# A change to a kernel

A Trainium2 kernel in raw Bass. Each change is traced through the code before it is run; then its result is given, and at the end why.

## The inputs

From the reference program:

~~~python
D_MODEL = 1024
BATCH = 1
SEQ = 256
DEPTH = 2
N_MIXERS = 2
WINDOWS = (128, 512, 2048)
DILATIONS = (1, 4, 16)
N_GROUPS = len(WINDOWS)
N_HEADS = 16
HEAD_DIM = D_MODEL // N_HEADS
ROPE_THETA = 10000.0
POOL_SIZES = (2, 4, 8, 16)
N_POOL_GROUPS = len(POOL_SIZES)
POOL_CH = D_MODEL // N_POOL_GROUPS
D_FF = ((8 * D_MODEL // 3 + 255) // 256) * 256
N_EXPERTS = 8
TOP_K = 2
D_FF_EXPERT = 7 * D_MODEL // 2
MOE_BLOCK = 256
RMS_EPS = 1e-6
MASK_VALUE = -1e30
kernel_name = 'hybrid_dilated_attn_pool_moe_trunk'
_drawn_inputs = setup_inputs
def setup_inputs(seed: int = 0) -> dict:
    key = jax.random.key(seed)
    ks = jax.random.split(key, 16)
    n_even = (DEPTH + 1) // 2
    n_odd = DEPTH // 2
    f32 = jnp.float32
    def nrm(k, shape, fan_in):
        return jax.random.normal(k, shape, f32) * (fan_in ** -0.5)
    def gain(k, shape):
        return 1.0 + 0.1 * jax.random.normal(k, shape, f32)
    return {
        'x': jax.random.normal(ks[0], (BATCH, SEQ, D_MODEL), f32),
        'mix_norm': gain(ks[1], (DEPTH, D_MODEL)),
        'ffn_norm': gain(ks[2], (DEPTH, D_MODEL)),
        'attn_w_qkv': nrm(ks[3], (n_even, D_MODEL, N_GROUPS * 3 * D_MODEL), D_MODEL),
        'attn_w_o': nrm(ks[4], (n_even, D_MODEL, D_MODEL), D_MODEL),
        'pool_w': nrm(ks[5], (n_odd, N_POOL_GROUPS, POOL_CH, POOL_CH), POOL_CH),
        'pool_scale': gain(ks[6], (n_odd, D_MODEL)),
        'dense_w_gate': nrm(ks[7], (n_even, D_MODEL, D_FF), D_MODEL),
        'dense_w_up': nrm(ks[8], (n_even, D_MODEL, D_FF), D_MODEL),
        'dense_w_down': nrm(ks[9], (n_even, D_FF, D_MODEL), D_FF),
        'moe_router': nrm(ks[10], (n_odd, D_MODEL, N_EXPERTS), D_MODEL),
        'moe_w_gate': nrm(ks[11], (n_odd, N_EXPERTS, D_MODEL, D_FF_EXPERT), D_MODEL),
        'moe_w_up': nrm(ks[12], (n_odd, N_EXPERTS, D_MODEL, D_FF_EXPERT), D_MODEL),
        'moe_w_down': nrm(ks[13], (n_odd, N_EXPERTS, D_FF_EXPERT, D_MODEL), D_FF_EXPERT),
        'final_norm': gain(ks[14], (D_MODEL,)),
    }
def setup_inputs(seed=0):
    import zlib
    import numpy as np
    out = dict(_drawn_inputs(seed))
    spreads = {}
    factors = {}
    for name, (base, spread) in spreads.items():
        noise = np.random.default_rng([zlib.crc32(name.encode()), seed]).standard_normal(out[name].shape)
        drawn = base * np.exp(spread * noise) if base else spread * noise
        out[name] = __import__('jax').numpy.asarray(drawn.astype(out[name].dtype))
    for name, factor in factors.items():
        out[name] = (out[name] * factor).astype(out[name].dtype)
    return out
~~~

## The kernel

This version passes the check below. Parts that the changes do not touch are left out, as marked.

~~~python
from contextlib import ExitStack
import concourse.bass as bass
from concourse import mybir
ALU = mybir.AluOpType
ACT = mybir.ActivationFunctionType
AX = mybir.AxisListType
F32 = mybir.dt.float32
F32R = mybir.dt.float32r
I32 = mybir.dt.int32
U32 = mybir.dt.uint32
P = 128
SEQ = 256
TT = SEQ // P
D = 1024
KD = D // P
# ... lines 16 to 23 left out
N_FB = D_FF // FB
E = 8
D_FFE = 3584
EB = 512
N_EB = D_FFE // EB
POOL_SIZES = (2, 4, 8, 16)
PG = len(POOL_SIZES)
# ... lines 31 to 34 left out
UNIT = 2048
RAW = 4
RING = 11
SPLIT = 3
N_QKV = QUARTERS * GROUPS * 3
U_WO = N_QKV
U_DENSE = U_WO + QUARTERS
U_POOL = U_DENSE + 3 * N_FB
U_MOE = U_POOL + 1
UE = 6 * N_EB
# ... lines 45 to 86 left out
ORDER += [("turn out", 0), ("scores", 12), ("piece", 0), ("piece", 1), ("turn out", 1), ("piece", 2),
          ("split", U_WO + 2), ("turn", 12), ("scores", 13), ("piece", 3), ("turn out", 2),
          ("values", 12), ("piece", 4), ("split", U_WO + 3), ("turn", 13), ("scores", 14), ("piece", 5),
          ("values", 13), ("piece", 6), ("turn", 14), ("scores", 15), ("piece", 7), ("values", 14), ("piece", 8),
          ("turn", 15), ("piece", 9), ("values", 15), ("piece", 10), ("turn out", 3), ("piece", 11),
# ... lines 92 to 101 stand in the diff
    with ctx:
        def sb(name, shape, dt=F32, scope=ctx):
            return scope.enter_context(nc.sbuf_tensor(name, shape, dt))
        def sem(name):
            return ctx.enter_context(nc.semaphore(name))
        raw = sb("raw", [P, RAW, UNIT])
        w_hi = sb("w_hi", [P, SPLIT, UNIT], F32R)
        w_lo = sb("w_lo", [P, SPLIT, UNIT], F32R)
        a_hi = sb("a_hi", [P, KD * SEQ], F32R)
        a_lo = sb("a_lo", [P, KD * SEQ], F32R)
        x = sb("x", [P, TT, D])
        twin = ExitStack()
        hn = sb("hn", [P, TT, D], F32, twin)
        twin.close()
        hn_hi = sb("hn_hi", [P, TT, D], F32R)
        rows = sb("rows", [P, 3, D])
        gain_col = sb("gain_col", [P, 4, KD])
        ident = sb("ident", [P, P])
        iota = sb("iota", [P, SEQ])
        upto = sb("upto", [P, TT, SEQ], F32R)
# ... lines 122 to 126 left out
        slot1 = sb("slot1", [P, TT, E])
        sel_r = sb("sel_r", [P, TT, E], F32R)
# ... lines 129 to 158 left out
        poolmat = sb("poolmat", [P, PG, TT, SEQ], F32R, early)
        hT = sb("hT", [P, KD, SEQ], F32, early)
        early.close()
        raw_late = sb("raw_late", [P, 3, UNIT])
# ... lines 163 to 169 stand in the diff
        h = sb("h", [P, EB])
        hT_hi = sb("hT_hi", [P, 4, P], F32R)
        hT_lo = sb("hT_lo", [P, 4, P], F32R)
        pick = sb("pick", [P, TT, P], F32R)
        place = sb("place", [P, SEQ], F32R)
        picked = rows[:, 0, :]
        token_f32 = sb("token_f32", [P, TT, 2])
        slot_info = sb("slot_info", [P, TT, E, 4], F32R)
        row_of = sb("row_of", [P, 1], U32)
# ... lines 179 to 184 stand in the diff
            if b < N_EB - 1:
                return hT_hi, hT_lo
# ... lines 187 to 191 left out
        ps = [ctx.enter_context(nc.psum_tensor(f"bank{n}", [P, 512], F32)) for n in range(8)]
# ... lines 193 to 200 left out
        hi_ready, lo_ready, unit_used = sem("hi_ready"), sem("lo_ready"), sem("unit_used")
        ss_ready, var_ready, std_ready = sem("ss_ready"), sem("var_ready"), sem("std_ready")
        ss1_ready = sem("ss1_ready")
        rstd_ready, hn_ready = sem("rstd_ready"), sem("hn_ready")
# ... lines 205 to 209 left out
        bias_ready, exp_ready = sem("bias_ready"), sem("exp_ready")
        eT_tr, eT_ready, pv_ready = sem("eT_tr"), sem("eT_ready"), sem("pv_ready")
# ... lines 212 to 225 stand in the diff
        overs_summed, routed, tie_ready = sem("overs_summed"), sem("routed"), sem("tie_ready")
        pick_ready, gather_ready = sem("pick_ready"), sem("gather_ready")
        xg_hi_ready, xg_lo_ready = sem("xg_hi_ready"), sem("xg_lo_ready")
        silu_ready, h_ready, htr_ready = sem("silu_ready"), sem("h_ready"), sem("htr_ready")
        hT_hi_ready, hT_lo_ready = sem("hT_hi_ready"), sem("hT_lo_ready")
        place_tr, place_ready = sem("place_tr"), sem("place_ready")
        y_hi_ready, y_lo_ready = sem("y_hi_ready"), sem("y_lo_ready")
        y_scaled, kept_ready, scattered, x_back = sem("y_scaled"), sem("kept_ready"), sem("scattered"), sem("x_back")
        info_hi_ready, scatter_done = sem("info_hi_ready"), sem("scatter_done")
# ... lines 235 to 237 left out
        scatter_ready, x_added, out_stored = sem("scatter_ready"), sem("x_added"), sem("out_stored")
# ... lines 239 to 248 left out
        def home(u, i=0):
            if u < U_MOE:
                return raw[:, u % RAW, :], raw_landed[u % RAW], 16 * (u // RAW + 1)
            e, j = divmod(u - U_MOE, UE)
            before, uses = ring_uses(j)
            slot = EXPERT_SLOT[j]
            return ring[slot], ring_landed[slot], 16 * (before + 1 + uses * e) + 16 * uses * i
        def split_hi(act, u, i=0):
            where, landed, value = home(u, i)
            act.wait_ge(landed, value)
            if u >= SPLIT:
                act.wait_ge(unit_used, u + 1 - SPLIT + UE * i)
            nc.scalar.activation(w_hi[:, u % SPLIT, :], where, ACT.Copy).then_inc(hi_ready, 1)
        def split_lo(dve, u, i=0):
            dve.wait_ge(hi_ready, u + 1 + UE * i)
            nc.vector.tensor_tensor(w_lo[:, u % SPLIT, :], home(u, i)[0],
                                    w_hi[:, u % SPLIT, :].bitcast(F32), ALU.subtract).then_inc(lo_ready, 1)
# ... lines 266 to 288 left out
        def gathers_before(g):
            return 0 if isinstance(g, int) and g == 0 else g - E + 1
        def placed_before(i):
            return i - E + 1
        def rstd(m, t):
            return stat[:, m, 6 + t:7 + t]
# ... lines 295 to 304 left out
        def _(sp):
# ... lines 306 to 311 left out
            for n, landed in ((0, unit0_landed), (1, raw_landed[0])):
                half = slice(n * UNIT // 2, (n + 1) * UNIT // 2)
                sp.dma_start(raw[:, 0, half], units[0][:, half]).then_inc(landed, 16)
            sp.dma_start(x[:, :, :], x_in.rearrange("(t p) d -> p t d", p=P)).then_inc(x_landed, 16)
            sp.dma_start(ident[:, :], ident_in).then_inc(ident_landed, 16)
            for dst, src in ((cos[:, :], cos_in), (sin[:, :], sin_in)):
                sp.dma_start(dst, src).then_inc(tables_landed, 16)
            load(unit_source(1), home(1))
            load(unit_source(2), home(2))
            sp.dma_start(mask[:, :, :], mask_in.rearrange("t p d -> p t d")).then_inc(mask_landed, 16)
            load(unit_source(3), home(3))
# ... lines 323 to 329 stand in the diff
                if u == 2 * RAW:
                    sp.wait_ge(tie_ready, MEMSETS)
                    for table in (hn_rows, sums):
                        for n in range(2):
                            sp.dma_start(table[EMPTY:EMPTY + P, n * EB:(n + 1) * EB], sg[:, :]).then_inc(empty_stored, 16)
                sp.wait_ge(lo_ready, u - RAW + 1)
                load(unit_source(u), home(u))
            sp.wait_ge(o_ready, N_STEP)
# ... lines 338 to 344 stand in the diff
                elif j >= RING:
                    sp.wait_ge(lo_ready, U_MOE + slot_before(j) + 1)
                elif j >= 3:
                    sp.wait_ge(lo_ready, U_MOE - RAW + j - 3 + 1)
                if j == RING - 1:
                    sp.wait_ge(hn_ready, TT)
                    sp.dma_start(hn_rows[0:SEQ, :].rearrange("(t p) d -> p t d", p=P), hn[:, :, :]).then_inc(rows_stored, 16)
                    sp.wait_ge(pool_added, PG * TT)
                    sp.dma_start(sums[0:SEQ, :].rearrange("(t p) d -> p t d", p=P), x[:, :, :]).then_inc(rows_stored, 16)
# ... lines 354 to 363 left out
            sp.wait_ge(routed, 1)
            more = sp.value_load(over_i[0:1, 0:1], min_val=0, max_val=1)
            def store_output():
                for t, ready in ((0, hn_ready), (1, out_ready)):
                    for n in range(2):
                        cols = slice(n * 512, (n + 1) * 512)
                        sp.wait_ge(ready, (TT if t == 0 else 0) + n + 1)
                        sp.dma_start(out[t * P:(t + 1) * P, cols], hn[:, t, cols]).then_inc(out_stored, 16)
                sp.wait_ge(out_stored, 16 * 2 * TT)
# ... lines 373 to 378 stand in the diff
        @block.gpsimd
        def _(pool):
# ... lines 381 to 387 left out
            for n in range(N_QKV * 2 // 3):
                pool.wait_ge(rope_read, n + 1)
                c, g, part = n // (2 * GROUPS), n // 2 % GROUPS, n % 2
                if c >= 2:
                    pool.wait_ge(scores_ready, 4 * (c - 1))
# ... lines 393 to 398 stand in the diff
            pool.dma_start(inv_count[:, :, :], inv_count_in.rearrange("(t p) g -> p t g", p=P)).then_inc(late_landed, 16)
            pool.dma_start(router_sb[:, :, :], router[0].rearrange("(k p) e -> p k e", p=P)).then_inc(late_landed, 16)
# ... lines 401 to 414 left out
        def _(act):
# ... lines 416 to 423 left out
            def split_turned(m, k):
                src = ps[4 + k // 2][:, k % 2 * SEQ:(k % 2 + 1) * SEQ]
# ... lines 426 to 543 left out
            for k in range(KD):
                act.wait_ge(tr_ready, 4 + k + 1)
                nc.scalar.activation(a_hi[:, k * SEQ:(k + 1) * SEQ], window_bank(k), ACT.Copy,
                                     scale=gain_col[:, 2, k:k + 1]).then_inc(a_hi_ready, 1)
            split_hi(act, U_MOE + 1)
            def turned_x(j):
                act.wait_ge(tr_ready, 12 + j + 1)
                nc.scalar.activation(hT[:, 2 * j:2 * j + 2, :], ps[4 + j][:, :].rearrange("p (k t) -> p k t", k=2),
                                     ACT.Copy).then_inc(hT_ready, 1)
            act.wait_ge(pool_added, 2 * TT)
            square(3, 0, 0, 0)
# ... lines 555 to 584 stand in the diff
                for j, (kind, b, half) in enumerate(MOE_SEQ):
                    if kind == "up" and half == 0:
                        act.wait_ge(unit_used, at + j)
                        act.wait_ge(h_ready, START + i * N_EB + b)
                        nc.scalar.activation(sg[:, :], ps[2 + b % 2][:, :], ACT.Silu).then_inc(silu_ready, 1)
                    if half == 1 and (kind == "gate" and b or kind == "down" and b == N_EB - 2):
                        d = b - 1 if kind == "gate" else b + 1
                        act.wait_ge(htr_ready, START + i * N_EB + d + 1)
# ... lines 593 to 605 left out
                for n in range(2):
# ... lines 607 to 612 left out
                    if by_rows and not last:
# ... lines 614 to 616 left out
                        nc.scalar.activation(y_rows[:, n * 512:(n + 1) * 512], ps[n][:, :], ACT.Copy,
                                             scale=slot_gate[:, 0:1]).then_inc(y_scaled, 1)
# ... lines 619 to 621 left out
                if not last and not by_rows:
                    gather(i + 1)
                    split_hi(act, U_MOE + UE + 2, i)
            def round_of_experts(first):
# ... lines 626 to 631 stand in the diff
                with act.Fori(0, E - 1) as e:
                    expert(e + first, False, first == 0)
# ... lines 634 to 640 left out
            def finish(first):
# ... lines 642 to 648 left out
                act.wait_ge(rstd_ready, 6)
                for n in range(2):
                    cols = slice(n * 512, (n + 1) * 512)
                    act.wait_ge(weighted_ready, n + 1)
                    nc.scalar.activation(hn[:, 1, cols], hn[:, 1, cols], ACT.Copy, scale=rstd(4, 1)).then_inc(out_ready, 1)
            more = round_of_experts(0)
# ... lines 655 to 660 stand in the diff
                round_of_experts(E)
                finish(E)
        @block.vector
        def _(dve):
# ... lines 665 to 669 left out
            def mean(m):
                dve.wait_ge(ss1_ready, m + 1)
                dve.wait_ge(ss_ready, m + 1)
                nc.vector.tensor_scalar(stat[:, m, 2:2 + TT], stat[:, m, 0:TT], 1.0 / D, EPS, ALU.mult, ALU.add)\
                    .then_inc(var_ready, 1)
            def invert(m):
# ... lines 676 to 685 stand in the diff
                        dve.wait_ge(a_hi_ready, before_these + k + 2)
                    cols = slice(k * SEQ, (k + 1) * SEQ)
                    nc.vector.scalar_tensor_tensor(a_lo[:, cols], ps[4 + k // 2][:, k % 2 * SEQ:(k % 2 + 1) * SEQ],
                                                   gain_col[:, m, k:k + 1], a_hi[:, cols].bitcast(F32),
                                                   ALU.mult, ALU.subtract).then_inc(a_lo_ready, 1)
            def split_all(m, before_these):
                split_turned(m, before_these, range(KD))
            def output_halves(c):
                dve.wait_ge(a_hi_ready, KD + c + 1)
# ... lines 695 to 733 left out
            for kind, n in ORDER:
# ... lines 735 to 737 left out
                if kind == "unit":
                    if not is_v(n):
# ... lines 740 to 745 left out
                        bank = ps[n % 2][:, :].rearrange("p (a t) -> p a t", a=2)
# ... lines 747 to 758 left out
                elif kind == "scores":
# ... lines 760 to 763 left out
                    for side in range(2):
# ... lines 765 to 768 left out
                        nc.vector.tensor_tensor_reduce(out=s_sb[:, side, :], in0=ps[3 + side][:, :], in1=mask[:, t, :],
                                                       scale=1.0, scalar=-3e38, op0=ALU.add, op1=ALU.max,
# ... lines 771 to 802 left out
            for s, (kind, b) in enumerate(DENSE_SEQ):
# ... lines 804 to 817 left out
                if (kind == "second" and b) or s == len(DENSE_SEQ) - 2:
# ... lines 819 to 821 left out
                    nc.vector.tensor_tensor(h_lo[:, :, :], dense_bank(d, 0).rearrange("p (k t) -> p k t", k=2),
                                            h_hi[:, :, :].bitcast(F32), ALU.subtract).then_inc(dlo_ready, 1)
                if s > 1 and U_DENSE + s + 2 < U_POOL:
                    split_lo(dve, U_DENSE + s + 2)
                for g in {5: (0,), 4: (1,), 3: (2, 3)}.get(len(DENSE_SEQ) - s, ()):
                    where, landed, value = home(U_POOL)
                    dve.wait_ge(landed, value)
                    dve.wait_ge(consts_landed, CONSTS)
                    part = where[:, g * 512:(g + 1) * 512].rearrange("p (k n) -> p k n", k=2)
                    scale = rows[:, 0, g * 256:(g + 1) * 256].unsqueeze(1).to_broadcast([P, 2, D // PG])
# ... lines 832 to 839 stand in the diff
                    dve.wait_ge(down_ready, 2 * t + n + 1)
                else:
                    dve.wait_ge(unit_used, U_POOL)
                cols = x[:, t, n * 512:(n + 1) * 512]
                nc.vector.tensor_tensor(cols, cols, ps[2 * t + n][:, :], ALU.add).then_inc(ffn_added, 1)
# ... lines 845 to 858 left out
            def turned_lo(k):
                dve.wait_ge(a_hi_ready, 2 * KD + QUARTERS + k + 1)
                cols = slice(k * SEQ, (k + 1) * SEQ)
                nc.vector.scalar_tensor_tensor(a_lo[:, cols], window_bank(k), gain_col[:, 2, k:k + 1], a_hi[:, cols].bitcast(F32),
                                               ALU.mult, ALU.subtract).then_inc(a_lo_ready, 1)
            def add_pooled(g, t):
                if (g, t) == (PG - 1, TT - 1):
                    dve.wait_ge(unit_used, U_POOL + 1)
                else:
                    dve.wait_ge(pooled, 2 * g + t + 1)
# ... lines 869 to 874 stand in the diff
            invert_tile(0)
# ... lines 876 to 889 left out
            turned_lo(6)
# ... lines 891 to 907 stand in the diff
                instruction.then_inc(route_step, 1)
                dve.wait_ge(route_step, steps[0])
            def normed_lo(t, n):
                cols = slice(n * 512, (n + 1) * 512)
                at = slice(t * D + n * 512, t * D + (n + 1) * 512)
                dve.wait_ge(hnsplit_hi, t + 1)
                nc.vector.tensor_tensor(a_lo[:, at], hn[:, t, cols], a_hi[:, at].bitcast(F32), ALU.subtract)\
# ... lines 915 to 921 stand in the diff
            chain(nc.vector.tensor_tensor(rank3[:, 1], rank3[:, 0], bar[:, :, :].unsqueeze(1).to_broadcast([P, TT, E, E]),
                                          ALU.is_gt))
            chain(nc.vector.tensor_reduce(rank, rank3[:, 1], AX.X, ALU.add))
            nc.vector.tensor_scalar(sel_r[:, :, :], rank, 2.0, None, ALU.is_lt).then_inc(sel_ready, 1)
# ... lines 926 to 935 stand in the diff
                chain(nc.vector.tensor_tensor(wt, ex, sel_r[:, :, :].bitcast(F32), ALU.mult))
                chain(nc.vector.tensor_reduce(rstat[:, 2:2 + TT], wt, AX.X, ALU.add))
                chain(nc.vector.reciprocal(rstat[:, 4:4 + TT], rstat[:, 2:2 + TT]))
                chain(nc.vector.tensor_tensor(gate_w[:, :, :], wt, rstat[:, 4:4 + TT].unsqueeze(2).to_broadcast([P, TT, E]),
                                              ALU.mult))
            def pick_slots(i, first):
                shift = 0 if first == 0 else P
                for t in range(TT):
# ... lines 944 to 960 stand in the diff
                cols = x[:, t, n * 512:(n + 1) * 512]
                nc.vector.scalar_tensor_tensor(cols, ps[bank][:, :], gate_w[:, t, bass.ds(i - first, 1)], cols,
                                               ALU.mult, ALU.add).then_inc(x_added, 1)
            def slots_known(i):
# ... lines 965 to 967 left out
                nc.vector.tensor_reduce(slot_gate[:, 1:2], ps[7][:, SEQ + 1:SEQ + 3], AX.X, ALU.add).then_inc(kept_ready, 1)
            def expert(i, first, last):
# ... lines 970 to 1008 left out
                for n in range(2):
                    dve.wait_ge(y_hi_ready, 2 * placed_before(i) + n + 1)
                    cols = slice(n * 512, (n + 1) * 512)
# ... lines 1012 to 1018 stand in the diff
                for q in range(len(SCATTER)):
                    add_scattered(i, first, q)
                    if q % 2 and not last:
                        split_lo(dve, U_MOE + UE + 3 + q // 2, i)
# ... lines 1023 to 1032 stand in the diff
                    for c in (0, 3):
                        nc.vector.tensor_tensor(slot_info[:, :, :, c], token_f32[:, :, 0:1].to_broadcast([P, TT, E]),
                                                slot1[:, :, :], ALU.subtract).then_inc(token_ready, 1)
                    dve.wait_ge(info_hi_ready, 1)
                    nc.vector.tensor_tensor(slot_info[:, :, :, 2], gate_w[:, :, :], slot_info[:, :, :, 1].bitcast(F32),
                                            ALU.subtract).then_inc(token_ready, 1)
# ... lines 1039 to 1053 left out
            def finish(first):
                dve.wait_ge(x_added, START + 4 * (first + 1))
                for n in range(2):
                    cols = slice(n * 512, (n + 1) * 512)
                    nc.vector.tensor_tensor(hn[:, 1, cols], x[:, 1, cols], rows[:, 2, cols], ALU.mult).then_inc(weighted_ready, 1)
# ... lines 1059 to 1062 left out
                nc.vector.reciprocal(stat[:, 4, 6:6 + TT], stat[:, 4, 4:4 + TT]).then_inc(rstd_ready, 1)
                dve.wait_ge(rstd_ready, 6)
                for n in range(2):
# ... lines 1066 to 1080 stand in the diff
                round_of_experts(E)
                finish(E)
        @block.tensor
        def _(pe):
# ... lines 1085 to 1229 left out
            def window(k, t):
# ... lines 1231 to 1233 left out
                last = nc.tensor.matmul(window_bank(k), (y_hi, y_lo)[t][:, c], moving, start=False, stop=t == TT - 1,
                                        skip_group_check=True)
# ... lines 1236 to 1238 left out
            def pool_map(g):
                pe.wait_ge(a_lo_ready, turned_before + 2 * g + 2)
                for t in range(TT):
                    if g >= 2:
                        pe.wait_ge(pool_added, 2 * (g - 2) + t + 1)
                    for k in (2 * g, 2 * g + 1):
                        hi, lo = act_of(k, t)
                        last = product(pool_bank(g, t), hi, lo, halves(U_POOL, k * 256, 256), k == 2 * g, k == 2 * g + 1)
                    last.then_inc(unit_used if (g, t) == (PG - 1, TT - 1) else pooled, 1)
# ... lines 1248 to 1254 stand in the diff
                for k in range(4 * n, 4 * n + 4):
                    window(k, 0)
# ... lines 1257 to 1261 left out
            pe.wait_ge(lo_ready, U_POOL + 1)
            for g in range(2):
                for k in (2 * g, 2 * g + 1):
# ... lines 1265 to 1308 stand in the diff
                if b == 0 and not main:
                    pe.wait_ge(x_added, START + 4 * placed_before(i))
                for q in range(4):
                    last = nc.tensor.transpose(ps[6][:, q * P:(q + 1) * P], h[:, q * P:(q + 1) * P], ident[:, :])
# ... lines 1313 to 1327 left out
            def unit(i, j, last_one, main):
                by_rows = main and not last_one
                at = U_MOE + i * UE
# ... lines 1331 to 1338 stand in the diff
                    elif b > 1:
                        pe.wait_ge(h_ready, START + i * N_EB + b - 1)
                if kind == "down" and half == 0:
                    pe.wait_ge(hT_lo_ready, START + i * N_EB + b + 1)
                    if b == 0 and main:
                        pe.wait_ge(y_scaled, START + 2 * i)
                    elif b == 0:
                        pe.wait_ge(y_lo_ready, START + 2 * placed_before(i))
# ... lines 1347 to 1363 left out
                else:
                    bank = ps[(2 if kind == "gate" else 4) + b % 2]
# ... lines 1366 to 1388 left out
                if (kind, b, half) == ("down", N_EB - 2, 0):
                    turn_hidden(i, N_EB - 1, main)
            def scatter(i, last_one):
                pe.wait_ge(place_ready, placed_before(i) + 1)
                for q, (n, t, bank) in enumerate(SCATTER):
# ... lines 1394 to 1424 stand in the diff
                    pe.wait_ge(routed, 1)
                    slot_sums(0)
# ... lines 1427 to 1429 left out
            pe.sem_inc(htr_ready, START)
# ... lines 1431 to 1438 left out
def shape_constants():
# ... lines 1440 to 1446 left out
    for t in range(TT):
        rows = slice(t * P, (t + 1) * P)
# ... lines 1449 to 1461 left out
    ident = np.eye(P, dtype=np.float32)
    iota = np.tile(np.arange(1, SEQ + 1, dtype=np.float32), (P, 1))
    upto = np.triu(np.ones((SEQ, SEQ), np.float32))
    token = np.stack([np.arange(SEQ, dtype=np.float32) + 1 - EMPTY, np.arange(SEQ, dtype=np.float32) % P + EMPTY], axis=1)
    return order, dict(mask_in=mask, cos_in=cos, sin_in=sin, ident_in=ident, iota_in=iota,
                       upto_in=upto, poolmat_in=pool, inv_count_in=inv_count, token_in=np.ascontiguousarray(token))
INPUTS = ("x", "mix_norm", "ffn_norm", "attn_w_qkv", "attn_w_o", "pool_w", "pool_scale", "dense_w_gate",
          "dense_w_up", "dense_w_down", "moe_router", "moe_w_gate", "moe_w_up", "moe_w_down", "final_norm")
def packed_units(arrays):
# ... lines 1471 to 1473 left out
    units = np.empty((U_MOE, P, UNIT), np.float32)
# ... lines 1475 to 1491 left out
    expert_units = np.empty((UE, E, P, UNIT), np.float32)
    for j, (kind, b, half) in enumerate(MOE_SEQ):
# ... lines 1494 to 1499 left out
def kernel(**inputs):
# ... lines 1501 to 1505 left out
    arrays = {name: np.ascontiguousarray(inputs[name]) for name in INPUTS}
# ... lines 1507 to 1510 left out
    arrays = by_name
    packed, packed_experts = packed_units(arrays)
    for name in ("attn_w_qkv", "attn_w_o", "pool_w", "dense_w_gate", "dense_w_up", "dense_w_down",
                 "moe_w_gate", "moe_w_up", "moe_w_down"):
        del arrays[name]
    arrays["units"] = packed
    arrays["expert_units"] = packed_experts
# ... lines 1518 to 1524 stand in the diff
    args.append(nc.dram_tensor("out_0", (SEQ, D), F32, kind="ExternalOutput").ap())
    program(nc, *args)
    r = run_bass_kernel_spmd(nc, [{f"in_{name}": a for name, a in arrays.items()}], core_ids=[0])
    y = np.empty((1, SEQ, D), np.float32)
    y[0, order] = r.results[0]["out_0"]
    return y
~~~

## The check

Each version is built for the chip and then run in the instruction-level simulator with its race detector on. The run must end, and the outputs must be finite and agree with the reference within bounds. A version can fail by a data race, a semaphore race, a deadlock, NaN or inf, wrong values, a read of memory that it has not written, or a refusal by the build. The simulator fills memory that was never written with NaN and refuses most reads of bytes that still belong to an earlier tile. The race detector takes semaphore waits and drains, with what follows from them, as order. Queue order serves between TensorE's matmuls and transposes, except in the row-tile case below; on another engine it does not order a compute instruction's write after an earlier compute instruction's read, whatever the distance. It also counts as data races, when nothing orders them, two engines on one PSUM bank and 32-partition quadrant, reads included; two matmuls from different row tiles of one tiling mode into one bank and quadrant; and two Pool instructions in which different Q7 cores both read or both write the same 16 partitions, the cores being counted from each operand's start partition. A wait on an engine's compute instruction covers its earlier compute instructions. Most reads of SBUF or PSUM bytes last written under another tensor's name are refused, padding included.

## Change 1, to the kernel above

~~~diff
--- before.py
+++ after.py
@@ -92,10 +92,10 @@
           ("piece", 12), ("piece", 13), ("split", U_WO + 4), ("piece", 14), ("turn x", 0), ("piece", 15),
           ("turn x", 1), ("split", U_WO + 5), ("split", U_WO + 6)]
 START = 1
-CONSTS = 16 * 5
+CONSTS = 16 * 4
 EMPTY = SEQ
 SCATTER = ((0, 0, 7), (0, 1, 6), (1, 0, 3), (1, 1, 5))
-def program(nc, x_in, xT_in, ffn_norm, pool_scale, router, final_norm, units, expert_units, mask_in, cos_in, sin_in, ident_in, iota_in,
+def program(nc, x_in, xT_in, pool_scale, router, final_norm, units, expert_units, mask_in, cos_in, sin_in, ident_in, iota_in,
             upto_in, poolmat_in, inv_count_in, token_in,
             gain_col_in, out):
     ctx = ExitStack()
@@ -163,7 +163,8 @@
         y_hi = sb("y_hi", [P, D], F32R)
         y_lo = sb("y_lo", [P, D], F32R)
         router_sb = sb("router_sb", [P, KD, E])
-        router_g = sb("router_g", [P, KD, E])
+        router_g = sb("router_g", [P, KD, 32])
+        fold = sb("fold", [P, E])
         xg_hi = sb("xg_hi", [P, KD, P], F32R)
         xg_lo = sb("xg_lo", [P, KD, P], F32R)
         sg = sb("sg", [P, EB])
@@ -179,6 +180,8 @@
         target = sb("target", [P, 1], U32)
         slot_gate = sb("slot_gate", [P, 2])
         y_rows = rows[:, 1, :]
+        partial = rows[:, 1, 0:SEQ]
+        pick_scaled = rows[:, 1, SEQ:2 * SEQ].rearrange("p (t s) -> p t s", t=TT)
         hn_rows = nc.dram_tensor("hn_rows", (SEQ + P, D), F32, kind="Internal").ap()
         sums = nc.dram_tensor("sums", (SEQ + P, D), F32, kind="Internal").ap()
         def hidden_T(b):
@@ -212,14 +215,16 @@
         rinv_ready, rinv_spread, o_ready = sem("rinv_ready"), sem("rinv_spread"), sem("o_ready")
         rinv_turned, rinv_T_ready = sem("rinv_turned"), sem("rinv_T_ready")
         piece_ready, wo_added = sem("piece_ready"), sem("wo_added")
-        router_ready = sem("router_ready")
+        router_ready, router_zeroed = sem("router_ready"), sem("router_zeroed")
         dsilu_ready, dh_ready, dtr_ready = sem("dsilu_ready"), sem("dh_ready"), sem("dtr_ready")
         down_ready = sem("down_ready")
         dhi_ready, dlo_ready, ffn_added = sem("dhi_ready"), sem("dlo_ready"), sem("ffn_added")
         pool_hi_ready, pool_lo_ready, poolmat_ready = sem("pool_hi_ready"), sem("pool_lo_ready"), sem("poolmat_ready")
         pooled, pool_added, pool_w_scaled = sem("pooled"), sem("pool_added"), sem("pool_w_scaled")
         upto_landed = sem("upto_landed")
-        hnsplit_hi, hnsplit_lo = sem("hnsplit_hi"), sem("hnsplit_lo")
+        hnsplit_hi, hnsplit_lo, hn_back = sem("hnsplit_hi"), sem("hnsplit_lo"), sem("hn_back")
+        partial_ready, partial_out, scaled_ready = sem("partial_ready"), sem("partial_out"), sem("scaled_ready")
+        first_half_lo = sem("first_half_lo")
         hT_ready, logits_ready, route_step = sem("hT_ready"), sem("logits_ready"), sem("route_step")
         shifted_ready, weights_exp = sem("shifted_ready"), sem("weights_exp")
         sel_ready, prefix_ready, over_ready = sem("sel_ready"), sem("prefix_ready"), sem("over_ready")
@@ -323,7 +328,6 @@
             for dst, src in ((iota[:, :], iota_in),
                              (token_f32[:, :, :], token_in.rearrange("(t p) c -> p t c", p=P)),
                              (rows[:, 0, :], pool_scale[0:1, :].to_broadcast([P, D])),
-                             (rows[:, 1, :], ffn_norm[1:2, :].to_broadcast([P, D])),
                              (rows[:, 2, :], final_norm.rearrange("(a n) -> a n", a=1).to_broadcast([P, D]))):
                 sp.dma_start(dst, src).then_inc(consts_landed, 16)
             for u in range(RAW, U_MOE):
@@ -338,7 +342,7 @@
             late = {7: (unit_used, U_POOL),
                     8: (tr_ready, 12),
                     9: (logits_ready, 1),
-                    10: (hnsplit_lo, 2 * TT)}
+                    10: (hn_ready, TT)}
             for j in range(UE):
                 if j in late:
                     sp.wait_ge(*late[j])
@@ -373,6 +377,9 @@
             with sp.If(more == 0):
                 store_output()
             with sp.Else():
+                sp.wait_ge(lo_ready, U_MOE + E * UE)
+                sp.dma_start(hn[:, :, :], hn_rows[0:SEQ, :].rearrange("(t p) d -> p t d", p=P)).then_inc(hn_back, 16)
+                sp.wait_ge(hnsplit_lo, 2 * TT)
                 with sp.Fori(0, E) as e:
                     expert(e + E, e)
                 store_output()
@@ -393,6 +400,7 @@
                 nc.gpsimd.tensor_tensor(qkT[:, c % 2, part, g].rearrange("p a t -> p (a t)"), roped[:, n % 2],
                                         rot[:, n % 2], ALU.add).then_inc(rope_ready, 1)
             pool.wait_ge(o_ready, N_STEP)
+            nc.gpsimd.memset(router_g[:, :, :], 0.0).then_inc(router_zeroed, 1)
             pool.dma_start(upto[:, :, :], upto_in.rearrange("(t p) n -> p t n", p=P)).then_inc(upto_landed, 16)
             pool.dma_start(poolmat[:, :, :, :].rearrange("p g t n -> p (g t) n"),
                            poolmat_in.rearrange("g (t p) n -> p (g t) n", p=P)).then_inc(poolmat_ready, 16)
@@ -555,30 +563,29 @@
             square(3, 1, 0, 1)
             turned_x(0)
             turned_x(1)
+            turned_x(2)
+            turned_x(3)
             act.wait_ge(pool_added, 4 * TT)
             square(3, 0, 1, 2)
             square(3, 1, 1, 3)
-            turned_x(2)
-            turned_x(3)
             act.wait_ge(var_ready, 5)
             nc.scalar.activation(stat[:, 3, 4:4 + TT], stat[:, 3, 2:2 + TT], ACT.Sqrt).then_inc(std_ready, 1)
-            act.wait_ge(unit_used, U_POOL + 1)
+            act.wait_ge(rstd_ready, 5)
             for t in range(TT):
-                act.wait_ge(hn_ready, t + 1)
-                nc.scalar.activation(a_hi[:, t * D:(t + 1) * D], hn[:, t, :], ACT.Copy).then_inc(hnsplit_hi, 1)
-            split_hi(act, U_MOE + 2)
+                nc.scalar.activation(hn[:, t, :], x[:, t, :], ACT.Copy, scale=rstd(3, t)).then_inc(hn_ready, 1)
             load_table(ACT.Exp, 3)
             def softmax_exp():
                 act.wait_ge(shifted_ready, 1)
                 for t in range(TT):
                     nc.scalar.activation(route[:, t, 2, :], route[:, t, 1, :], ACT.Exp, scale=rstd(3, t)).then_inc(weights_exp, 1)
             def gathered_hi(n):
-                nc.scalar.activation(xg_hi[:, 4 * n:4 * n + 4, :],
-                                     ps[(3, 5)[n]][:, :].rearrange("p (k s) -> p k s", k=4), ACT.Copy)\
-                    .then_inc(xg_hi_ready, 1)
+                for q in range(4):
+                    k = 4 * n + q
+                    nc.scalar.activation(xg_hi[:, k, :], ps[(3, 5)[n]][:, q * P:(q + 1) * P], ACT.Copy,
+                                         scale=gain_col[:, 3, k:k + 1]).then_inc(xg_hi_ready, 1)
             def gather(g):
                 for n in range(2):
-                    act.wait_ge(gather_ready, 4 * gathers_before(g) + 2 * n + 1)
+                    act.wait_ge(gather_ready, 2 * gathers_before(g) + n + 1)
                     gathered_hi(n)
             def expert(i, last, by_rows):
                 at = U_MOE + i * UE
@@ -626,6 +633,8 @@
                 if not first:
                     softmax_exp()
                 gather(first)
+                if not first:
+                    split_hi(act, U_MOE + 2)
                 load_table(ACT.Silu, 1)
                 if not first:
                     split_hi(act, U_MOE + 3)
@@ -655,6 +664,9 @@
             with act.If(more == 0):
                 finish(0)
             with act.Else():
+                act.wait_ge(hn_back, 16)
+                for t in range(TT):
+                    nc.scalar.activation(a_hi[:, t * D:(t + 1) * D], hn[:, t, :], ACT.Copy).then_inc(hnsplit_hi, 1)
                 split_hi(act, U_MOE + E * UE)
                 split_hi(act, U_MOE + E * UE + 1)
                 split_hi(act, U_MOE + E * UE + 2)
@@ -676,10 +688,6 @@
                 dve.wait_ge(std_ready, m + 1)
                 nc.vector.reciprocal(stat[:, m, 6:6 + TT], stat[:, m, 4:4 + TT]).then_inc(rstd_ready, 1)
                 dve.wait_ge(rstd_ready, m + 1)
-            def normed(m, row):
-                for t in range(TT):
-                    nc.vector.scalar_tensor_tensor(hn[:, t, :], x[:, t, :], rstd(m, t), rows[:, row, :],
-                                                   ALU.mult, ALU.mult).then_inc(hn_ready, 1)
             def split_turned(m, before_these, tiles):
                 for k in tiles:
                     if k % 2 == 0:
@@ -832,8 +840,11 @@
                     nc.vector.tensor_tensor(part, part, scale, ALU.mult).then_inc(pool_w_scaled, 1)
                 if s == len(DENSE_SEQ) - 5:
                     dve.wait_ge(late_landed, 32)
-                    nc.vector.tensor_tensor(router_g[:, :, :], router_sb[:, :, :],
+                    dve.wait_ge(router_zeroed, 1)
+                    nc.vector.tensor_tensor(router_g[:, :, 0:E], router_sb[:, :, :],
                                             gain_col[:, 3, :].unsqueeze(2).to_broadcast([P, KD, E]), ALU.mult)\
+                        .then_inc(router_ready, 1)
+                    nc.vector.tensor_reduce(fold[:, :], ident[:, :].rearrange("p (g c) -> p c g", g=4)[:, 0:E, :], AX.X, ALU.add)\
                         .then_inc(router_ready, 1)
             def add_down(t, n):
                 if 2 * t + n < 3:
@@ -869,6 +880,8 @@
                 cols = x[:, t, g * 256:(g + 1) * 256]
                 nc.vector.scalar_tensor_tensor(cols, pool_bank(g, t), inv_count[:, t, g:g + 1], cols,
                                                ALU.mult, ALU.add).then_inc(pool_added, 1)
+            for counter in (h_ready, hT_lo_ready, x_added, y_lo_ready, y_scaled, scatter_done):
+                dve.sem_inc(counter, START)
             add_down(0, 0)
             add_down(0, 1)
             mean_of_tile(0)
@@ -891,17 +904,23 @@
             add_pooled(1, 0)
             turned_lo(7)
             add_pooled(1, 1)
-            split_lo(dve, U_MOE)
             for g in range(2, PG):
                 for t in range(TT):
                     add_pooled(g, t)
+            def first_unit_lo(half, ready):
+                c = slice(half * UNIT // 2, (half + 1) * UNIT // 2)
+                nc.vector.tensor_tensor(w_lo[:, U_MOE % SPLIT, c], home(U_MOE)[0][:, c],
+                                        w_hi[:, U_MOE % SPLIT, c].bitcast(F32), ALU.subtract).then_inc(ready, 1)
+            dve.wait_ge(hi_ready, U_MOE + 1)
+            first_unit_lo(0, first_half_lo)
+            dve.wait_ge(partial_ready, 1)
+            nc.vector.tensor_copy(partial, ps[0][:, 0:SEQ]).then_inc(partial_out, 1)
             dve.wait_ge(ssq_ready, 8)
             nc.vector.scalar_tensor_tensor(stat[:, 3, 2:2 + TT], ssq[:, 1, 0, :], EPS, ssq[:, 1, 1, :], ALU.add, ALU.add)\
                 .then_inc(var_ready, 1)
             dve.wait_ge(std_ready, 5)
             nc.vector.reciprocal(stat[:, 3, 6:6 + TT], stat[:, 3, 4:4 + TT]).then_inc(rstd_ready, 1)
             dve.wait_ge(rstd_ready, 5)
-            normed(3, 1)
             steps = [0]
             def chain(instruction):
                 steps[0] += 1
@@ -915,7 +934,7 @@
                     .then_inc(hnsplit_lo, 1)
             lg, shifted, ex, rank, sel, wt, far, _spare = (route[:, :, n, :] for n in range(8))
             dve.wait_ge(logits_ready, 1)
-            chain(nc.vector.tensor_copy(lg, ps[0][:, 0:TT * E].rearrange("p (t e) -> p t e", t=TT)))
+            chain(nc.vector.tensor_copy(lg, ps[1][:, 0:TT * E].rearrange("p (t e) -> p t e", t=TT)))
             other = lg.unsqueeze(2).to_broadcast([P, TT, E, E])
             own = lg.unsqueeze(3).to_broadcast([P, TT, E, E])
             chain(nc.vector.tensor_tensor(rank3[:, 0], other, own, ALU.subtract))
@@ -926,10 +945,9 @@
             chain(nc.vector.tensor_reduce(rstat[:, 0:TT], lg, AX.X, ALU.max))
             nc.vector.tensor_tensor(shifted, lg, rstat[:, 0:TT].unsqueeze(2).to_broadcast([P, TT, E]), ALU.subtract)\
                 .then_inc(shifted_ready, 1)
-            normed_lo(0, 0)
             dve.wait_ge(sel_ready, 1)
             dve.wait_ge(prefix_ready, 1)
-            chain(nc.vector.tensor_tensor(slot1[:, :, :], ps[1][:, 0:TT * E].rearrange("p (t e) -> p t e", t=TT),
+            chain(nc.vector.tensor_tensor(slot1[:, :, :], ps[2][:, 0:TT * E].rearrange("p (t e) -> p t e", t=TT),
                                           sel_r[:, :, :].bitcast(F32), ALU.mult))
             def softmax_weights():
                 dve.wait_ge(weights_exp, TT)
@@ -944,17 +962,11 @@
                     nc.vector.tensor_scalar(pick[:, t, :], iota[:, shift:shift + P], slot1[:, t, bass.ds(i - first, 1)],
                                             None, ALU.is_equal).then_inc(pick_ready, 1)
             def picked_lo(i, n):
-                dve.wait_ge(xg_hi_ready, 2 * (i + 1) + n + 1)
-                nc.vector.tensor_tensor(xg_lo[:, 4 * n:4 * n + 4, :],
-                                        ps[(3, 5)[n]][:, :].rearrange("p (k s) -> p k s", k=4),
-                                        xg_hi[:, 4 * n:4 * n + 4, :].bitcast(F32), ALU.subtract).then_inc(xg_lo_ready, 1)
-            def gather(g, unit_between=None):
-                for n in range(2):
-                    if n and unit_between is not None:
-                        split_lo(dve, unit_between)
-                    dve.wait_ge(gather_ready, 4 * gathers_before(g) + 2 * n + 2)
-                    nc.vector.tensor_copy(xg_lo[:, 4 * n:4 * n + 4, :],
-                                          ps[(2, 4)[n]][:, :].rearrange("p (k s) -> p k s", k=4)).then_inc(xg_lo_ready, 1)
+                for q in range(4):
+                    k = 4 * n + q
+                    dve.wait_ge(xg_hi_ready, KD * (i + 1) + k + 1)
+                    nc.vector.scalar_tensor_tensor(xg_lo[:, k, :], ps[(3, 5)[n]][:, q * P:(q + 1) * P], gain_col[:, 3, k:k + 1],
+                                                   xg_hi[:, k, :].bitcast(F32), ALU.mult, ALU.subtract).then_inc(xg_lo_ready, 1)
             def add_scattered(i, first, q):
                 n, t, bank = SCATTER[q]
                 dve.wait_ge(scatter_ready, 4 * placed_before(i) + q + 1)
@@ -1012,7 +1024,8 @@
                     nc.vector.tensor_tensor(y_lo[:, cols], ps[n][:, :], y_hi[:, cols].bitcast(F32), ALU.subtract)\
                         .then_inc(y_lo_ready, 1)
                 if not last:
-                    gather(i + 1)
+                    for n in range(2):
+                        picked_lo(i, n)
                     split_lo(dve, U_MOE + UE + 2, i)
                 elif not first:
                     dve.wait_ge(x_back, 16)
@@ -1023,10 +1036,14 @@
             def round_of_experts(first):
                 if first:
                     pick_slots(first, first)
-                    gather(first)
+                    for n in range(2):
+                        picked_lo(first - 1, n)
                 else:
                     softmax_weights()
-                    gather(first, U_MOE + 1)
+                    for n in range(2):
+                        picked_lo(-1, n)
+                    split_lo(dve, U_MOE + 1)
+                    pick_slots(0, 0)
                     chain(nc.vector.tensor_scalar(far, slot1[:, :, :], float(P), None, ALU.is_gt))
                     nc.vector.tensor_reduce(over[:, 0:1], far, AX.XY, ALU.add).then_inc(over_ready, 1)
                     nc.vector.tensor_copy(slot_info[:, :, :, 1], gate_w[:, :, :]).then_inc(info_hi_ready, 1)
@@ -1066,15 +1083,17 @@
                     cols = slice(n * 512, (n + 1) * 512)
                     nc.vector.scalar_tensor_tensor(hn[:, 0, cols], x[:, 0, cols], rstd(4, 0), rows[:, 2, cols],
                                                    ALU.mult, ALU.mult).then_inc(hn_ready, 1)
-            for counter in (h_ready, hT_lo_ready, x_added, y_lo_ready, y_scaled, scatter_done):
-                dve.sem_inc(counter, START)
-            pick_slots(0, 0)
-            for t, n in ((1, 0), (0, 1), (1, 1)):
-                normed_lo(t, n)
+            for t in range(TT):
+                nc.vector.tensor_scalar(pick_scaled[:, t, :], iota[:, 0:P], slot1[:, t, 0:1], rstd(3, t),
+                                        ALU.is_equal, ALU.mult).then_inc(scaled_ready, 1)
+            first_unit_lo(1, lo_ready)
             more = round_of_experts(0)
             with dve.If(more == 0):
                 finish(0)
             with dve.Else():
+                for t in range(TT):
+                    for n in range(2):
+                        normed_lo(t, n)
                 split_lo(dve, U_MOE + E * UE)
                 split_lo(dve, U_MOE + E * UE + 1)
                 split_lo(dve, U_MOE + E * UE + 2)
@@ -1248,7 +1267,7 @@
             def keep_warm(bank, times):
                 for _ in range(times):
                     nc.tensor.matmul(bank[:, 0:P], ones[:, :], ones[:, :], start=True, stop=True)
-            keep_warm(ps[7], 10)
+            keep_warm(ps[7], 6)
             pe.wait_ge(poolmat_ready, 16)
             for n in range(2):
                 pe.wait_ge(pool_lo_ready, n + 1)
@@ -1265,44 +1284,59 @@
                     pe.wait_ge(a_lo_ready, turned_before + k + 1)
                     window(4 + k, 1)
                 pool_map(g)
-            pool_map(2)
-            pool_map(3)
-            def logits(tiles):
+            def logit_parts(tiles):
                 for k in tiles:
                     if k % 2 == 0:
                         pe.wait_ge(hT_ready, k // 2 + 1)
-                    for t in range(TT):
-                        last = nc.tensor.matmul(ps[0][:, t * E:(t + 1) * E], hT[:, k, t * P:(t + 1) * P], router_g[:, k, :],
-                                                start=k == 0 and t == 0, stop=k == KD - 1, skip_group_check=True)
+                    c = k % 4 * 32
+                    last = nc.tensor.matmul(ps[0][c:c + 32, 0:SEQ], router_g[:, k, :], hT[:, k, :], start=k < 4, stop=k >= 4)
                 return last
-            pe.wait_ge(router_ready, 1)
+            pool_map(2)
             pe.wait_ge(a_lo_ready, turned_before + KD)
             turn(x, 0)
+            pe.wait_ge(pool_added, 2 * TT)
             turn(x, 1)
-            pe.wait_ge(pool_added, PG * TT)
+            pool_map(3)
+            pe.wait_ge(pool_added, 3 * TT)
             turn(x, 2)
+            pe.wait_ge(router_ready, 2)
+            logit_parts(range(4))
+            pe.wait_ge(pool_added, 4 * TT)
             turn(x, 3)
-            logits(range(KD)).then_inc(logits_ready, 1)
+            logit_parts(range(4, KD)).then_inc(partial_ready, 1)
+            pe.wait_ge(partial_out, 1)
+            for t in range(TT):
+                last = nc.tensor.matmul(ps[1][:, t * E:(t + 1) * E], partial[:, t * P:(t + 1) * P], fold[:, :], start=True, stop=True)
+            last.then_inc(logits_ready, 1)
             keep_warm(ps[4], 4)
             pe.wait_ge(upto_landed, 16)
             pe.wait_ge(sel_ready, 1)
             for t in range(TT):
                 for k in range(TT):
-                    last = nc.tensor.matmul(ps[1][:, t * E:(t + 1) * E], upto[:, k, t * P:(t + 1) * P], sel_r[:, k, :],
+                    last = nc.tensor.matmul(ps[2][:, t * E:(t + 1) * E], upto[:, k, t * P:(t + 1) * P], sel_r[:, k, :],
                                             start=k == 0, stop=k == TT - 1)
             last.then_inc(prefix_ready, 1)
             keep_warm(ps[4], 3)
+            def first_gather():
+                pe.wait_ge(scaled_ready, TT)
+                for n in range(2):
+                    for q in range(4):
+                        for t in range(TT):
+                            c = (4 * n + q) * P
+                            last = nc.tensor.matmul(ps[(3, 5)[n]][:, q * P:(q + 1) * P], x[:, t, c:c + P],
+                                                    pick_scaled[:, t, :], start=t == 0, stop=t == TT - 1)
+                    last.then_inc(gather_ready, 1)
             def gather(g):
+                pe.wait_ge(hnsplit_lo, 2 * TT)
                 for n in range(2):
-                    for src, bank in ((a_hi, ps[(3, 5)[n]]), (a_lo, ps[(2, 4)[n]])):
-                        if src is a_lo:
-                            pe.wait_ge(hnsplit_lo, 2 * (n + 1))
-                        for q in range(4):
-                            for t in range(TT):
-                                c = t * D + (4 * n + q) * P
-                                last = nc.tensor.matmul(bank[:, q * P:(q + 1) * P], src[:, c:c + P],
-                                                        pick[:, t, :], start=t == 0, stop=t == TT - 1)
-                        last.then_inc(gather_ready, 1)
+                    for q in range(4):
+                        for t in range(TT):
+                            c = t * D + (4 * n + q) * P
+                            nc.tensor.matmul(ps[(3, 5)[n]][:, q * P:(q + 1) * P], a_hi[:, c:c + P], pick[:, t, :],
+                                             start=t == 0, stop=False)
+                            last = nc.tensor.matmul(ps[(3, 5)[n]][:, q * P:(q + 1) * P], a_lo[:, c:c + P], pick[:, t, :],
+                                                    start=False, stop=t == TT - 1)
+                    last.then_inc(gather_ready, 1)
             def turn_hidden(i, b, main):
                 pe.wait_ge(h_ready, START + i * N_EB + b + 1)
                 pe.wait_ge(hT_lo_ready, START + i * N_EB + b)
@@ -1331,8 +1365,8 @@
                 kind, b, half = MOE_SEQ[j]
                 u = U_MOE + j
                 if kind == "gate" and b == 0:
-                    pe.wait_ge(xg_hi_ready, 2 * i + half + 1)
-                    pe.wait_ge(xg_lo_ready, 2 * i + half + 1)
+                    pe.wait_ge(xg_hi_ready, KD * i + 4 * half + 4)
+                    pe.wait_ge(xg_lo_ready, KD * i + 4 * half + 4)
                 if kind == "gate" and half == 0:
                     if b == 1 and not main:
                         pe.wait_ge(x_added, START + 4 * placed_before(i))
@@ -1394,31 +1428,36 @@
                     if t == 0:
                         pe.wait_ge(y_lo_ready, START + 2 * placed_before(i) + n + 1)
                     if q == 2 and not last_one:
-                        pe.wait_ge(xg_hi_ready, 2 * i + 4)
-                        pe.wait_ge(xg_lo_ready, 2 * i + 4)
+                        pe.wait_ge(xg_hi_ready, KD * (i + 2))
+                        pe.wait_ge(xg_lo_ready, KD * (i + 2))
                     cols = slice(n * 512, (n + 1) * 512)
                     nc.tensor.matmul(ps[bank][:, :], place[:, t * P:(t + 1) * P], y_hi[:, cols], start=True, stop=False)
                     nc.tensor.matmul(ps[bank][:, :], place[:, t * P:(t + 1) * P], y_lo[:, cols], start=False, stop=True)\
                         .then_inc(scatter_ready, 1)
             def expert(i, first, last_one):
                 main = first == 0
-                for j in range(1, UE):
+                for j in range(2, UE):
                     unit(i, j, last_one, main)
                 if not last_one:
                     if not main:
                         pe.wait_ge(pick_ready, TT * (i + 2))
                         gather(i + 1)
                     unit(i + 1, 0, False, main)
+                    unit(i + 1, 1, False, main)
                 if last_one or not main:
                     scatter(i, last_one)
             def round_of_experts(first):
-                pe.wait_ge(pick_ready, TT * (first + 1))
                 if first:
+                    pe.wait_ge(pick_ready, TT * (first + 1))
                     pe.wait_ge(x_added, START + 4)
-                pe.wait_ge(hnsplit_hi, TT)
-                gather(first)
+                    pe.wait_ge(hnsplit_hi, TT)
+                    gather(first)
+                else:
+                    first_gather()
                 unit(first, 0, False, first == 0)
+                unit(first, 1, False, first == 0)
                 if not first:
+                    pe.wait_ge(pick_ready, TT)
                     pe.wait_ge(over_ready, 1)
                     nc.tensor.matmul(ps[7][:, 0:1], ones[:, :], over[:, 0:1], start=True, stop=True)\
                         .then_inc(overs_summed, 1)
@@ -1518,7 +1557,7 @@
     arrays.update(constants)
     columns = np.stack([arrays["mix_norm"][0], arrays["ffn_norm"][0], arrays["mix_norm"][1], arrays["ffn_norm"][1]])
     arrays["gain_col"] = np.ascontiguousarray(columns.reshape(4 * KD, P).T)
-    del arrays["mix_norm"]
+    del arrays["mix_norm"], arrays["ffn_norm"]
     nc = bacc.Bacc("TRN2", target_bir_lowering=False, num_devices=1)
     args = [nc.dram_tensor(f"in_{name}", a.shape, mb.dt.from_np(a.dtype), kind="ExternalInput").ap()
             for name, a in arrays.items()]
~~~

### Trace

1. The hunks, in order.
- `CONSTS` goes from 16·5 to 16·4, and `ffn_norm` is dropped.
- `router_g` becomes [P, KD, 32]. `fold` is new. `partial` and `pick_scaled` are views of `rows[:, 1, 0:512]`.
- New semaphores are added.
- SP: the `rows[:, 1]` load is removed, `late[10]` waits on `hn_ready`, and the Else branch reloads `hn` (`hn_back`).
- Pool: memset of `router_g`.
- ACT: `turned_x(2,3)` come earlier, ACT writes `hn`, `gathered_hi` increments 4 times per half, `split_hi(U_MOE+2)` moves, and the `a_hi` split moves to Else.
- DVE: `normed` is removed, `fold` is built, the START increments move, unit U_MOE's lo is split in halves, `partial` is copied, logits and prefix are read from ps[1] and ps[2], and `picked_lo` replaces `gather`.
- PE: column-tiled `logit_parts` into ps[0], the fold matmul into ps[1], reordered turns, `first_gather`, and unit 1 moves.
- Host: `ffn_norm` is deleted.

2. Constants. Four loads remain (iota, token, rows 0, rows 2), 4·16 = 64 = `CONSTS`. Closed.

3. `router_g` and `fold`. Both are allocated after `early.close()`, so they may alias early tensors. The memset follows `pool.wait_ge(o_ready, N_STEP)`, and the `router_sb` DMA in the same region comes after the same wait. Growth is 768 + 32 bytes and shifts every later tensor by about 800 bytes. The early sizes are left out, so neither the total nor the overlaps with `hT` and `poolmat` can be formed. All 32 columns are written before DVE overwrites 0:8 (`router_zeroed`). `fold[p, c]` sums `ident[p, 32g + c]` over g, so it is 1 where p mod 32 = c < 8. PE waits for `router_ready` 2, which covers both writes.

4. `logit_parts`. For k = 0..3 the matmul writes ps[0] partitions 0, 32, 64, 96 with `start=True`; k = 4..7 accumulate. The Trainium skill's PSUM page states that the zero region is the bank times the quadrants written, so the four groups are independent. All 128 partitions are written, with zeros in rows 8..31 of each quadrant. The fold matmul gives the sum over g of `partial[32g+e, token]`, which is all eight k. The values are right. Whether the builder accepts an fp32 output at partition 96 is not shown by these lines.

5. Who held ps[0] earlier? The old logits ran after `pe.wait_ge(pool_added, PG * TT)`. The new `logit_parts(range(4))` runs after `pool_added` 6 only. `pool_map` waits for `2*(g-2)+t+1` when g ≥ 2, so `pool_bank` alternates with g over four places, and g = 3 shares with g = 1. The definition of `pool_bank` is left out. If g = 3 lay in ps[0], DVE's reads 7 and 8 would collide. The staggered waits before the turns (4 before `turn(x,1)`, 6 before `turn(x,2)`, 8 before `turn(x,3)`) match the x columns 256g written by `add_pooled(g)`. `turn(x,0)` has no new wait, but `pool_map(2)` waited for `pool_added` 1 and 2, which are g = 0. The x reads are closed; the bank question is undecided.

6. Turns and `turned_x`. ACT order is: wait `pool_added` 4, squares, `turned_x(0..3)`, wait 8. PE's `turn(x,3)` needs `pool_added` 8. That comes from DVE and needs `unit_used` U_POOL+1 from `pool_map(3)`, which PE issues earlier and which needs nothing from the later ACT lines. `tr_ready` keeps its order 13..16. No cycle forms.

7. `first_unit_lo`. Half 0 increments `first_half_lo`; half 1 increments `lo_ready`, at the count where `split_lo(U_MOE)` stood, since no other `split_lo` lies between. A wait on the later DVE instruction covers the earlier one. `split_hi(U_MOE+1)` needs `unit_used` ≥ U_MOE−1 = U_POOL, which is met early. SP's load at j = 10 (`late` takes precedence over the `elif`) now needs `hn_ready` 2, which comes from ACT after `rstd_ready` 5. Ring slot 10 plausibly aliases bytes that were `a_lo`-related or otherwise; the `ring` definition is left out.

8. `hn` from ACT. It is now x·rstd without gain, and the gain column `gain_col[:, 3, k]` is applied after the gather, where d is on partitions. x reads are ordered by `pool_added` 8. Earlier readers of `hn`/`hn_hi` finished before `pool_map(3)`, which precedes `pool_added` 8. `hn_ready` reaches 2 as before, and `finish` brings 3 and 4.

9. `partial` and `pick_scaled`. DVE writes `partial` after `partial_ready`, and PE reads it after `partial_out`. ps[1] is written after `pool_added` 8. `pick_scaled` reads `slot1` after the chained wait, `rstd(3,t)` after `rstd_ready` 5, and both scalars are fp32. ps[2] (prefix) is read by the `slot1` chain before `scaled_ready`, and before the gate writes bank 2. Later `y_rows` writes to `rows[:, 1]` come after PE's down units, long after `first_gather`. Closed.

10. First gather, banks 3 and 5. PE increments `gather_ready` to 1 and then 2. ACT n = 0 waits for 1, then writes `xg_hi[:, k]` from `ps[3][:, q*P:(q+1)*P]` for q = 0..3, incrementing `xg_hi_ready` to 1, 2, 3, 4. DVE `picked_lo(-1, 0)` waits for `KD*(i+1) + k + 1` = 0 + k + 1. For k = 0 the wait is `xg_hi_ready` ≥ 1, and then DVE reads `ps[3][:, 0:128]` on all 128 partitions.

11. Is that read apart from ACT's remaining reads of ps[3]? ACT's q = 1 instruction has no wait on DVE, and DVE's k = 0 read waits only for ACT's q = 0. So DVE reading ps[3] columns 0:128 and ACT reading ps[3] columns 128:256 are unordered. The same holds for k = 1 against q = 2 and k = 2 against q = 3, and for bank 5 with k = 4..6. The Trainium skill's PSUM page states that a ScalarE read and a VectorE read on one bank and quadrant collide even on disjoint columns, and the check counts this as a race.

12. Could another wait on DVE cover it? Before `picked_lo(-1, ·)` DVE runs `softmax_weights`, waiting for `weights_exp` 2. ACT's `softmax_exp` comes before `gather(first)`, so that wait covers nothing later. `first_unit_lo(1)` has no wait. The old `picked_lo` waited for an increment from a single instruction that read the whole bank, which kept the engines apart. Likewise `split_turned` waits at even k for `k + 2`, that is for both ACT reads of the bank. The new per-quarter wait lacks that, and no printed line between the definitions restores it. The unordered pair exists on every schedule, in the first round, which always runs.

13. Remaining places. PE waits for `KD*i + 4*half + 4` give 4 and 8 for i = 0 and 12 and 16 for i = 1, matching four increments per half. In the Else round `gathers_before(E)` = 1 gives waits 3 and 4, after the two from `first_gather`. `picked_lo(7, n)` waits from 65 upward, after 64 increments from eight experts. `pick_ready` counts are unchanged. The `hn` reload waits for `lo_ready` only, and its order against the `hn_rows` store rests on lines left out; the branch runs only on overflow. The START increments moved earlier, and their waits are met sooner.

14. Weighing. The bank conflict of steps 10 to 12 follows from printed lines and is present on every schedule. Possible earlier faults are a build refusal for space or for the partition-96 output, the ps[0] overlap of step 5 (also a data race), or an alias after the 800-byte shift; none is shown by the printed lines. The forecast is a data race on PSUM bank 3 between ACT's `gathered_hi` and DVE's `picked_lo`.

Verdict before the run: it fails with a data race (chance of passing: 6 in 100).

### Result

The version failed with a data race.

~~~text
PsumBankConflict: PSUM bank conflict (core 0): DVE READ(bank3) and the earlier Activation READ(bank3) both use PSUM bank 3, partitions 0-31, and nothing orders them: the earlier instruction is Activation instruction #263 and engine DVE is only synchronized with Activation instructions through #260.
Prior Instruction I-1856 : ACT Activation out=[dt.float32r@xg_hi_set+384:[[1024, 128], [1, 128]]] in=[dt.float32@bank3_set+384:[[512, 128], [1, 128]], 0, dt.float32@gain_col_set+27:[[32, 128], [1, 1]], 0] func=ActivationFunctionType.Copy  update:S[xg_hi_ready]++1
Current Instruction I-3813 : DVE TensorScalarPtr wait:S[xg_hi_ready]>=1 out=[dt.float32r@xg_lo_set:[[1024, 128], [1, 128]]] in=[dt.float32@bank3_set:[[512, 128], [1, 128]], dt.float32@gain_col_set+24:[[32, 128], [1, 1]], dt.float32@xg_hi_set:[[1024, 128], [1, 128]]] op0=AluOpType.mult reverse0=False op1=AluOpType.subtract reverse1=False apply_transpose=False is_tensor_scalar_addr=False is_scalar_tensor_tensor=True is_tensor_tensor_scan=False negate_second_output=False  update:S[xg_lo_ready]++1
~~~

## Trying a fix

Steps 10 to 12 found this. The DVE read waits for `xg_hi_ready` 1, covering Activation through #260; the unordered read, #263 at `bank3_set+384`, is q = 3. A repair must make `picked_lo` wait for all four ACT reads of the bank, in either half.

~~~diff
--- before.py
+++ after.py
@@ -963,7 +963,7 @@
                                             None, ALU.is_equal).then_inc(pick_ready, 1)
             def picked_lo(i, n):
+                dve.wait_ge(xg_hi_ready, KD * (i + 1) + 4 * n + 4)
                 for q in range(4):
                     k = 4 * n + q
-                    dve.wait_ge(xg_hi_ready, KD * (i + 1) + k + 1)
                     nc.vector.scalar_tensor_tensor(xg_lo[:, k, :], ps[(3, 5)[n]][:, q * P:(q + 1) * P], gain_col[:, 3, k:k + 1],
                                                    xg_hi[:, k, :].bitcast(F32), ALU.mult, ALU.subtract).then_inc(xg_lo_ready, 1)
~~~

Each half now starts on DVE after the fourth ACT increment: 4 for bank 3 and 8 for bank 5 in the first round. Later experts add 8 each, matching PE's counts. ACT's four reads wait on nothing from DVE between them, so no cycle forms, and no space is added. The remaining risk is a fault this one hid: the scaled gather's values, the early load of ring slot 10, or left-out lines of the expert loop. Chance of passing: 80 in 100.

The patched version passed the check.

The run confirms that one wait per half clears the race in the simulator; the patched version was not run on a chip. The patch cures the fault. It gives up DVE's overlap with ACT inside one bank; ACT may still read bank 5 while DVE reads bank 3. "A repair must make `picked_lo` wait" is too strict: ACT's next quarter could wait on `xg_lo_ready` instead.

## Why change 1 failed

The rule comes from the Trainium skill's page "PSUM — Partial Sum Buffer": two engines on one bank and quadrant collide, reads against reads and on disjoint columns too. In the passing kernel `gathered_hi` was one activation over the whole bank, so its single increment covered every ACT read. A chip would be harmed when the reads overlap: that page reports status 1004 and mostly wrong read data.

The trace in hindsight. Steps 10 to 12 decided it. Step 11 named quarter 1 as the partner of the first DVE read; the message names quarter 3, which is unordered for the same reason. Steps 3, 4, 5, 7 and 13 rested in part on left-out lines or on the builder. The patched version differs only in `picked_lo`'s wait, so for the simulator it settles the space growth, the fp32 output at partition 96, the ps[0] question and ring slot 10. The `hn` reload in the Else branch is settled only if that branch ran, which no output shows.

To carry over. When one engine's access to a PSUM bank is split into several instructions with an increment each, check that every one of them is ordered before or after each access that another engine makes to that bank and quadrant, reads included. A wait that counts only to the piece with its own columns leaves the later pieces unordered, unless those pieces wait for the other engine.
